# A change to a kernel

A Trainium2 kernel in raw Bass. Each change is traced through the code before it is run; then its result is given, and at the end why.

## The inputs

From the reference program:

~~~python
D_MODEL = 1024
BATCH = 1
SEQ = 2048
DEPTH = 1
CHUNK = 64
SB_BLOCK = 128
PLE_DIM = 256
MIX_WIDTH = D_MODEL
SB_WIDTH = MIX_WIDTH // 2
ML_WIDTH = MIX_WIDTH - SB_WIDTH
SB_HEADS = 8
SB_HEAD_DIM = SB_WIDTH // SB_HEADS
ML_HEADS = 4
ML_HEAD_DIM = ML_WIDTH // ML_HEADS
CONV_K = 4
EPS = 1e-6
SPLIT_SIZES = (SB_WIDTH, SB_WIDTH, SB_WIDTH, SB_WIDTH, ML_WIDTH, ML_WIDTH, ML_WIDTH, ML_WIDTH, ML_WIDTH, ML_HEADS, ML_HEADS)
N_IN = 4 * SB_WIDTH + 5 * ML_WIDTH + 2 * ML_HEADS
kernel_name = 'hybrid_stickbreaking_mlstm_block'
_drawn_inputs = setup_inputs
def setup_inputs(seed: int = 0) -> dict:
    key = jax.random.key(seed)
    ks = jax.random.split(key, 15)
    nrm = jax.random.normal
    f32 = jnp.float32
    return {
        'x': nrm(ks[0], (BATCH, SEQ, D_MODEL), f32),
        'p': nrm(ks[1], (DEPTH, BATCH, SEQ, PLE_DIM), f32),
        'pre_norm_w': 1.0 + 0.05 * nrm(ks[2], (DEPTH, D_MODEL), f32),
        'w_in': nrm(ks[3], (DEPTH, D_MODEL, N_IN), f32) * D_MODEL ** -0.5,
        'ml_conv_w': nrm(ks[4], (DEPTH, CONV_K, 2 * ML_WIDTH), f32) * CONV_K ** -0.5,
        'ml_conv_b': 0.02 * nrm(ks[5], (DEPTH, 2 * ML_WIDTH), f32),
        'ml_i_bias': 0.1 * nrm(ks[6], (DEPTH, ML_HEADS), f32),
        'ml_f_bias': jnp.linspace(3.0, 6.0, ML_HEADS, dtype=f32)[None, :] + 0.01 * nrm(ks[7], (DEPTH, ML_HEADS), f32),
        'sb_norm_w': 1.0 + 0.05 * nrm(ks[8], (DEPTH, SB_WIDTH), f32),
        'ml_norm_w': 1.0 + 0.05 * nrm(ks[9], (DEPTH, ML_WIDTH), f32),
        'w_out': nrm(ks[10], (DEPTH, MIX_WIDTH, D_MODEL), f32) * MIX_WIDTH ** -0.5,
        'post_norm_w': 1.0 + 0.05 * nrm(ks[11], (DEPTH, D_MODEL), f32),
        'ple_w_up': nrm(ks[12], (DEPTH, PLE_DIM, D_MODEL), f32) * PLE_DIM ** -0.5,
        'ple_w_gate': nrm(ks[13], (DEPTH, D_MODEL, D_MODEL), f32) * D_MODEL ** -0.5,
        'ple_b_gate': 0.02 * nrm(ks[14], (DEPTH, D_MODEL), f32),
    }
def setup_inputs(seed=0):
    import zlib
    import numpy as np
    out = dict(_drawn_inputs(seed))
    spreads = {}
    factors = {'ml_conv_b': 5.754, 'ml_i_bias': 64.0, 'ple_b_gate': 22.889}
    for name, (base, spread) in spreads.items():
        noise = np.random.default_rng([zlib.crc32(name.encode()), seed]).standard_normal(out[name].shape)
        drawn = base * np.exp(spread * noise) if base else spread * noise
        out[name] = __import__('jax').numpy.asarray(drawn.astype(out[name].dtype))
    for name, factor in factors.items():
        out[name] = (out[name] * factor).astype(out[name].dtype)
    return out
~~~

## The kernel

This version passes the check below. Parts that the changes do not touch are left out, as marked.

~~~python
from contextlib import ExitStack
import concourse.bass as bass
import concourse.mybir as mybir
P = 128
F32 = mybir.dt.float32
F32R = mybir.dt.float32r
BF16 = mybir.dt.bfloat16
ALU = mybir.AluOpType
ACT = mybir.ActivationFunctionType
AX = mybir.AxisListType
SEQ, D_MODEL, PLE = 2048, 1024, 256
SB_WIDTH, ML_WIDTH = 512, 512
SB_HEADS, SB_DIM = 8, 64
ML_HEADS, ML_DIM = 4, 128
# ... lines 15 to 18 left out
TOK = SEQ // P
KT = D_MODEL // P
GROUP = 512
TG = SEQ // GROUP
BANKS = 4
GATES = 2 * ML_HEADS
GATE_COL = 4 * SB_WIDTH + 5 * ML_WIDTH
EARLY = (0, 1, 2, 4, 5)
LATE = (6, 3, 8, 7)
GROUPS = len(EARLY)
MASKED = -1e30
BIG = 2.0 ** 100
LN_MAX = 40.0
def until(engine, semaphore, count):
# ... lines 33 to 39 stand in the diff
        sems = []
        def sem(name):
            sems.append(ctx.enter_context(nc.semaphore(name)))
            return sems[-1]
# ... lines 44 to 52 left out
        mean_eps = sb("a_mean_eps", [P, 2])
        rstd = sb("a_rstd", [P, 2])
# ... lines 55 to 62 stand in the diff
        stage_lo = [sb(f"stage_lo{i}", [P, GROUP], F32R) for i in range(2)]
        conv_in = [t[:, 0:GROUP + HALO].bitcast(F32) for t in stage_hi]
        conv_out = [t[:].bitcast(F32) for t in stage_lo]
        pt = [ctx.enter_context(nc.psum_tensor(f"a_pt{i}", [P, GROUP], F32)) for i in range(2)]
        po = [ctx.enter_context(nc.psum_tensor(f"a_po{i}", [P, GROUP], F32)) for i in range(BANKS)]
# ... lines 68 to 80 left out
        wg_loaded = sem("wg_loaded")
        w_hi_done = sem("w_hi_done")
# ... lines 83 to 88 stand in the diff
        stored = [sem(f"stored{i}") for i in range(BANKS)]
        staged_hi = [sem(f"staged_hi{i}") for i in range(2)]
# ... lines 91 to 123 left out
        block = ctx.enter_context(nc.Block())
        @block.gpsimd
        def _(pool):
# ... lines 127 to 132 stand in the diff
            for n in range(4):
                ks = slice(n * KT // 4, (n + 1) * KT // 4)
                pool.dma_start(w_raw[:, ks, :], w_view[:, ks, 0:GROUP]).then_inc(first_w_loaded[n], 16)
            with nc.allow_non_contiguous_dma("eight gate columns"):
                pool.dma_start(wg_raw[:], w_view[:, :, GATE_COL:GATE_COL + GATES]).then_inc(wg_loaded, 16)
            with pool.Fori(0, TOK // 2) as n:
                for i in range(2):
# ... lines 140 to 142 left out
                    nc.gpsimd.tensor_tensor(m, mean_sq[:, i:i + 1], eps[:], ALU.add).then_inc(mean_eps_done, 1)
                    pool.wait_ge(mean_eps_done, 2 * n + (i + 1))
                    nc.gpsimd.tensor_tensor(rstd[:, i:i + 1], m, minus_half[:], ALU.pow).then_inc(rstd_done, 1)
            for g, columns in enumerate(EARLY[1:] + LATE[:1]):
                pool.wait_ge(w_lo_done, (g + 1) * KT)
                pool.dma_start(w_raw[:], w_view[:, :, columns * GROUP:(columns + 1) * GROUP]).then_inc(w_loaded, 16)
        @block.sync
        def _(sp):
# ... lines 151 to 154 left out
            def store_qk(n, t, rows, cols):
                i = t % 2
                sp.wait_ge(staged_hi[i], 2 * n + (t // 2 + 1))
                sp.dma_start(qk_hi[rows, cols], stage_hi[i][:, 0:GROUP].bitcast(F32)).then_inc(stored_hi[i], 16)
                sp.wait_ge(evacuated[t], n + 2)
                sp.dma_start(qk_lo[rows, cols], stage_lo[i][:].bitcast(F32)).then_inc(stored_lo[i], 16)
            def store_v(m, t):
                i, n = t % 2, m + 2 * TG
                rows = bass.ds((m * BANKS + t) * P, P)
# ... lines 164 to 196 left out
            for m in range(TG):
                for t in range(TG):
                    store_qk(m + TG, t, slice((m + TG) * P, (m + TG + 1) * P), slice(t * GROUP, (t + 1) * GROUP))
# ... lines 200 to 206 left out
            for m in range(2 * TG):
                for t in range(TG):
                    sp.wait_ge(staged[t], m + 2)
# ... lines 210 to 218 stand in the diff
            sp.wait_ge(u_stored, 16 * 2 * TOK)
        @block.scalar
        def _(act):
# ... lines 222 to 227 left out
            def high(q, j):
                for h in range(2):
                    act.wait_ge(xpose_done, 8 * q + (2 * j + h + 1))
                    nc.scalar.copy(uT_hi[:, 4 * h:4 * h + 4, bass.ds((4 * q + j) * P, P)],
                                   pt[h][:].rearrange("p (k t) -> p k t", k=4)).then_inc(u_hi_done, 1)
            def split(g, ks=range(KT)):
                if g > 0:
                    act.wait_ge(w_loaded, 16 * g)
                for k in ks:
# ... lines 237 to 242 left out
                    nc.scalar.copy(w_hi[:, k, :], w_raw[:, k, :]).then_inc(w_hi_done, 1)
# ... lines 244 to 250 left out
            def evacuate_conv(g):
                def silu(m, t):
                    act.wait_ge(tap_done, TG * CONV_K * m + CONV_K * (TG * TG * (g - 3) + t + 3))
                    act.wait_ge(stored[t], 16 * m + (16 * ((g - 3) * TG + 1)))
                    nc.scalar.activation(stage[t], conv_out[t % 2], ACT.Silu).then_inc(staged[t], 1)
                def tile(m, t):
                    act.wait_ge(out_ready, 4 * m + (16 * g + t + 2))
                    act.wait_ge(halo_done, TG * m + (TG * TG * (g - 3) + t + 1))
                    nc.scalar.copy(conv_in[t % 2][:, HALO:], po[t][:]).then_inc(evacuated[t], 1)
# ... lines 260 to 280 left out
            last_tiles(first_tile, lambda ks: split(1, ks))
            for g, evacuate in ((1, evacuate_hi(1, 1.0)),
# ... lines 283 to 294 stand in the diff
                              (tap_done, 2 * CONV_K)] +
                             [(s, 1) for s in evacuated + staged] +
                             [(s, 16) for s in stored + stored_hi + stored_lo]):
# ... lines 298 to 304 left out
            def low(q, j):
                for h in range(2):
                    dve.wait_ge(u_hi_done, 8 * q + (2 * j + h + 1))
                    hi = uT_hi[:, 4 * h:4 * h + 4, bass.ds((4 * q + j) * P, P)].bitcast(F32)
                    nc.vector.tensor_tensor(uT_lo[:, 4 * h:4 * h + 4, bass.ds((4 * q + j) * P, P)],
                                            pt[h][:].rearrange("p (k t) -> p k t", k=4), hi,
                                            ALU.subtract).then_inc(u_lo_done, 1)
            def split(g, ks=range(KT)):
                for k in ks:
                    dve.wait_ge(w_hi_done, KT * g + (k + 1))
                    nc.vector.tensor_tensor(w_lo[:, k, :], w_raw[:, k, :], w_hi[:, k, :].bitcast(F32),
                                            ALU.subtract).then_inc(w_lo_done, 1)
# ... lines 317 to 324 left out
            def convolve(g):
                def tile(m, t):
# ... lines 327 to 341 left out
                    for j in range(1, CONV_K):
                        dve.wait_ge(tap_done, TG * CONV_K * m + (CONV_K * (n + 2) + j))
                        nc.vector.scalar_tensor_tensor(out=out, in0=x_in_[:, j:j + GROUP], scalar=w[j], in1=out,
                                                       op0=ALU.mult, op1=ALU.add).then_inc(tap_done, 1)
# ... lines 346 to 362 left out
            last_tiles(first_tile, lambda ks: split(1, ks))
            for g, evacuate in ((1, evacuate_lo(1, 1.0)),
# ... lines 365 to 372 stand in the diff
                        dve.wait_ge(stored_hi[i], 16 * (6 * TG + 1))
                        dve.wait_ge(stored_lo[i], 16 * (6 * TG + 1))
# ... lines 375 to 382 stand in the diff
            def turn(q, j):
                i = j % 2
                pe.wait_ge(x_read, 4 * q + (j + 3))
                for h in range(2):
                    pe.wait_ge(u_lo_done, 8 * q + (2 * j + h + 3))
                    for k in range(4):
                        mm = pe.transpose(pt[h][:, k * P:(k + 1) * P],
                                          xn[i][:, (4 * h + k) * P:(4 * h + k + 1) * P], ident[:])
                    mm.then_inc(xpose_done, 1)
            def first_tile(q, j):
                pe.wait_ge(evacuated[j], q + 1)
                pe.wait_ge(u_lo_done, 8 * q + (8 + 4))
                final = isinstance(q, int) and 4 * q + j == 4 * TG - 1
                for k in range(KT):
                    pe.wait_ge(w_lo_done, k + 1)
                    for n, (w_part, u_part) in enumerate(PARTS):
                        w, u = (w_hi, w_lo)[w_part], (uT_hi, uT_lo)[u_part]
                        mm = pe.matmul(po[j][:], w[:, k, j * P:(j + 1) * P], u[:, k, bass.ds(q * GROUP, GROUP)],
                                       start=(k == 0 and n == 0), stop=(k == KT - 1 and n == 2))
                    if final and k < KT - 1:
                        mm.then_inc(w_used, 1)
                mm.then_inc(out_ready, 1)
# ... lines 405 to 412 left out
            def group(g, transposed):
                for m in range(TG):
                    for t in range(BANKS):
                        pe.wait_ge(evacuated[t], TG * g + (m + 1))
                        first, final = (m, t) == (0, 0), (m, t) == (TG - 1, BANKS - 1)
                        for k in range(KT):
                            if first:
                                pe.wait_ge(w_lo_done, KT * g + (k + 1))
                            for n, (w_part, u_part) in enumerate(PARTS):
                                w, u = (w_hi, w_lo)[w_part], (uT_hi, uT_lo)[u_part]
# ... lines 423 to 427 left out
                                mm = pe.matmul(po[t][:], lhsT, rhs, start=(k == 0 and n == 0),
                                               stop=(k == KT - 1 and n == 2))
                            if final and k < KT - 1:
                                mm.then_inc(w_used, 1)
                        mm.then_inc(out_ready, 1)
            group(1, True)
            group(2, False)
# ... lines 435 to 452 stand in the diff
        def sem(name):
            return ctx.enter_context(nc.semaphore(name))
        def psum(name, shape):
            return ctx.enter_context(nc.psum_tensor(name, shape, F32))
        BUFS, YS, PARTS, QS, US = 12, 4, 3, 3, 3
# ... lines 458 to 523 left out
        consts_ready = sem("b_consts_ready")
        q_loaded = [sem(f"q_loaded{s}") for s in range(QS)]
        k_loaded = [sem(f"k_loaded{s}") for s in range(2)]
        v_loaded = [sem(f"b_v_loaded{s}") for s in range(2)]
# ... lines 528 to 560 left out
        def load_q(sp, n):
            head, group = groups[n]
            rows, cols, s = (slice(head * SB_DIM, (head + 1) * SB_DIM), slice(group * GROUP, (group + 1) * GROUP),
                             n % QS)
            for tile, part in ((qst_hi, qk_hi), (qst_lo, qk_lo)):
                sp.dma_start(tile[s][0:SB_DIM, :].bitcast(F32), part[rows, cols]).then_inc(q_loaded[s], 16)
                sp.dma_start(tile[s][SB_DIM:, :].bitcast(F32), part[rows, cols]).then_inc(q_loaded[s], 16)
        def load_k(sp, head, cols, loaded):
            rows = slice(SB_WIDTH + head * SB_DIM, SB_WIDTH + (head + 1) * SB_DIM)
            sp.dma_start(kst[head % 2][0:SB_DIM, cols].bitcast(F32), qk_hi[rows, cols]).then_inc(loaded, 16)
            sp.dma_start(kst[head % 2][SB_DIM:, cols].bitcast(F32), qk_lo[rows, cols]).then_inc(loaded, 16)
        def load_v(sp, head, tiles, loaded):
            rows = v_pair[head:head + 1, tiles.start * P:tiles.stop * P, :, :]
            sp.dma_start(v[head % 2][:, tiles, :].bitcast(F32), rows.rearrange("a (j p) b d -> p (a j) (b d)", p=P))\
                .then_inc(loaded, 16)
        def load_u(sp, f):
            sp.dma_start(u_in[f % US][:].bitcast(F32), u_pair[f % TOK]).then_inc(u_loaded[f % US], 16)
        H = ML_HEADS
        R = H * TOK
# ... lines 580 to 588 left out
        def _(pool):
# ... lines 590 to 595 left out
            nc.gpsimd.affine_select(out=ident_b[:], in_=ident_b[:], compare_op=ALU.not_equal, fill=1.0, base=0,
                                    pattern=[[-1, P]], channel_multiplier=1).then_inc(consts_ready, 1)
            nc.gpsimd.affine_select(out=future[:], in_=future[:], compare_op=ALU.is_gt, fill=MASK, base=0,
                                    pattern=[[-1, P]], channel_multiplier=1).then_inc(consts_ready, 1)
            nc.gpsimd.affine_select(out=ident[:], in_=ident[:], compare_op=ALU.not_equal, fill=1.0, base=0,
                                    pattern=[[-1, P]], channel_multiplier=1).then_inc(consts_ready, 1)
# ... lines 602 to 606 left out
            def split(m):
# ... lines 608 to 610 left out
                until(pool, av_done, m - PARTS + 1)
                nc.gpsimd.tensor_copy(hi[:, cols], raw).then_inc(hi_done, 1)
                pool.wait_ge(hi_done, m + 1)
                nc.gpsimd.tensor_tensor(lo[:, cols], raw, hi[:, cols].bitcast(F32), ALU.subtract).then_inc(lo_done, 1)
            def mlstm_constants():
                for t in (ml.ident, g.m_before, ml.ident_b, ml.hidden, ml.sel, ml.state):
                    nc.gpsimd.memset(t[:], 0.0).then_inc(g.zeroed, 1)
                nc.gpsimd.memset(g.one[:], 1.0).then_inc(g.consts_ready, 1)
                pool.wait_ge(g.zeroed, 6)
                for t in (ml.ident, ml.ident_b):
                    nc.gpsimd.affine_select(out=t[:], in_=t[:], compare_op=ALU.not_equal, fill=1.0, base=0,
# ... lines 622 to 629 stand in the diff
                    nc.gpsimd.memset(ml.vx[s][:, :, ML_DIM:ML_V], 1.0).then_inc(g.consts_ready, 1)
            for n in range(STEPS):
# ... lines 632 to 638 left out
        def _(sp):
# ... lines 640 to 648 left out
            def load_late_w(n):
                until(sp, late_w_lo_done, KT * (n - 1))
                cols = slice(LATE[n] * GROUP, (LATE[n] + 1) * GROUP)
                sp.dma_start(w_raw[:], w_view[:, :, cols]).then_inc(late_w_loaded, 16)
            def load_mlstm(c):
                sp.wait_ge(late_stored[0], 16 * ((len(LATE) - 1) * TOK // 2 + 1))
                sp.wait_ge(late_stored[1], 16 * ((len(LATE) - 1) * TOK // 2 + 1))
                rows = slice(c * P, (c + 1) * P)
# ... lines 657 to 661 left out
            def step(n):
# ... lines 663 to 691 left out
                if n == heads[SB_HEADS - 1] + V_LAG + 2:
                    sp.wait_ge(av_done, heads[SB_HEADS - 1])
                    for c in range(2):
                        sp.dma_start(ml.qk[c], ml_t[:, c * P:(c + 1) * P].rearrange("(j p) t -> p j t", p=P))\
                            .then_inc(ml.qk_loaded[c], 16)
                for k in range(4, KT):
                    if n == LATE_STEPS + (k - 4) // 2 + 1:
# ... lines 699 to 706 stand in the diff
                            .then_inc(g.f_loaded, 16)
                    sp.dma_start(g.i_row[:], rows[0]).then_inc(g.i_loaded, 16)
                    for h in range(H):
                        sp.dma_start(g.bias[h * TOK:(h + 1) * TOK, 0:1], ml_i_bias[0:1, h:h + 1].broadcast_to([TOK, 1]))\
# ... lines 711 to 731 stand in the diff
                sp.wait_ge(y_stored[s], 16 * len(groups) // 2)
                sp.wait_ge(late_stored[s], 16 * TILES // 2)
        @block.tensor
        def _(pe):
            def free_turned(slot):
                if slot >= 2:
                    kind, n = turnings[slot - 2]
                    if kind == "gates":
                        pe.wait_ge(g.dve, GATE_READ[n])
                    else:
                        pe.wait_ge(aT_done if kind == "job" else o_read, n + 1)
            def turn(m):
# ... lines 744 to 747 left out
                for r in range(r0, 4):
                    mm = pe.transpose(turned[slot % 2][:, r * P:(r + 1) * P], buf[(tile + r) % BUFS][:, key:key + P],
                                      ident[:])
                mm.then_inc(turned_done, 1)
# ... lines 752 to 784 left out
            def turn_o(m):
                if m in ends:
# ... lines 787 to 790 left out
                    for r in range(4):
                        mm = pe.transpose(turned[slot % 2][:, r * P:(r + 1) * P], o_sb[k % 2][:, r * P:(r + 1) * P],
                                          ident[:])
                    mm.then_inc(o_turned, 1)
            def project(n):
# ... lines 796 to 800 left out
                for i in passes:
                    k, part = i // 3, i % 3
# ... lines 803 to 849 left out
        def _(act):
# ... lines 851 to 880 left out
            def split_w(n):
                for late_n in range(1, len(LATE)):
                    for k in range(KT):
                        if n == split_step(late_n, k) + 1:
# ... lines 885 to 889 left out
                            nc.scalar.copy(w_hi[:, k, :], w_raw[:, k, :]).then_inc(late_w_hi_done, 1)
            def split_w_out(k):
                act.wait_ge(ml.norm_w_loaded, 32)
# ... lines 893 to 896 left out
            def gates_exp(n):
                if n == 21:
                    act.wait_ge(g.dve, 1)
                    nc.scalar.activation(g.sp_row[:], g.f_row[:], ACT.Exp).then_inc(g.act, 1)
# ... lines 901 to 909 left out
                if n == 41:
                    act.wait_ge(g.dve, 14)
                    nc.scalar.activation(g.carry_row[:], g.m_row[:], ACT.Exp, bias=g.m_col[:, 0:1], scale=-1.0)\
                        .then_inc(g.act, 1)
# ... lines 914 to 919 stand in the diff
                    carry_over(n - C_LAG)
                if has(n - R_LAG):
# ... lines 922 to 934 left out
        def _(dve):
            def scan(u):
# ... lines 937 to 944 left out
                nc.vector.tensor_tensor_scan(down, y[u % YS][:, 1:keys][:, ::-1], down, b[:, keys - 1:keys],
                                             ALU.add, ALU.subtract).then_inc(log_done, 1)
# ... lines 947 to 955 left out
            def seed(u):
                if not units[u][5]:
# ... lines 958 to 960 left out
                    nc.vector.tensor_tensor(last_key, carry[:, before:before + 1], last_key, ALU.subtract)\
                        .then_inc(seed_done, 1)
            def add_o(m):
                if m in ends:
                    k = ends.index(m)
                    dve.wait_ge(o_turned, k + 1)
                    until(dve, y_stored[k % 2], k // 2 * 16)
                    nc.vector.tensor_reduce(y_out[k % 2][:], turned[slot_of_out[k] % 2][:]
# ... lines 969 to 976 stand in the diff
                    dve.wait_ge(g.act, 2)
                    nc.vector.scalar_tensor_tensor(out=g.sp_row[:], in0=g.sp_row[:], scalar=LN_MAX, in1=g.f_row[:],
                                                   op0=ALU.min, op1=ALU.max).then_inc(g.dve, 1)
                if n == 25:
                    dve.wait_ge(g.dve, 2)
# ... lines 982 to 988 stand in the diff
                if n == 27:
                    dve.wait_ge(g.dve, 4)
# ... lines 991 to 996 left out
                if n == 34:
                    dve.wait_ge(g.dve, 6)
                    dve.wait_ge(g.zeroed, 2)
                    for h in range(H):
# ... lines 1001 to 1009 left out
                if n == 36:
                    dve.wait_ge(g.dve, 9)
                    nc.vector.tensor_tensor(g.chunk_decay[:], g.m_before[:], g.neg_m_end[:], ALU.add)\
                        .then_inc(g.dve, 2)
                if n == 39:
# ... lines 1015 to 1017 left out
                    nc.vector.tensor_scalar(ml.neg_m_row[:], g.a_max[:], g.m_col[:, 0:1], -1.0, ALU.max, ALU.mult)\
                        .then_inc(g.dve, 1)
                if n == 40:
# ... lines 1021 to 1026 stand in the diff
                    nc.vector.tensor_copy(ml.cols[:, 0:KEY, :, :].rearrange("p q h c -> p (q h c)"),
                                          bank[:, 0:KEY * R]).then_inc(g.dve, 1)
                    nc.vector.tensor_scalar_mul(ml.cols[:, KEY, :, :].rearrange("p h c -> p (h c)"),
                                                bank[:, KEY * R:(KEY + 1) * R], ML_SCALE).then_inc(g.dve, 1)
                    nc.vector.tensor_copy(ml.decay[:].rearrange("p h c -> p (h c)"), bank[:, 4 * R:5 * R])\
                        .then_inc(g.dve, 1)
            def split_w(n):
                for late_n in range(1, len(LATE)):
                    for k in range(KT):
                        if n == split_step(late_n, k) + 2:
                            dve.wait_ge(late_w_hi_done, KT * (late_n - 1) + k + 1)
                            nc.vector.tensor_tensor(w_lo[:, k, :], w_raw[:, k, :], w_hi[:, k, :].bitcast(F32),
                                                    ALU.subtract).then_inc(late_w_lo_done, 1)
            def split_w_out(k):
                dve.wait_ge(ml.norm_w_loaded, 32)
# ... lines 1042 to 1058 left out
def split_weights(nc, tiles, raw, hi, lo, loaded, hi_done, lo_done):
    N = len(raw)
    every = range(len(tiles))
    def load(sp, ks=every):
# ... lines 1063 to 1065 left out
    def high(act, ks=every):
        for k in ks:
            act.wait_ge(loaded[k % N], 16 * (k // N + 1))
            nc.scalar.copy(hi[k], raw[k % N][:, 0:D_MODEL]).then_inc(hi_done, 1)
    def low(dve, ks=every):
        for k in ks:
            dve.wait_ge(hi_done, k + 1)
            nc.vector.tensor_tensor(lo[k], raw[k % N][:, 0:D_MODEL], hi[k].bitcast(F32), ALU.subtract)\
                .then_inc(lo_done, 1)
# ... lines 1075 to 1080 stand in the diff
            return ctx.enter_context(nc.sbuf_tensor(name, shape, dt))
        H = ML_HEADS
        self.ident = sb("c_ident", [P, P])
        self.minus_half = sb("c_minus_half", [P, SB_HEADS + H])
# ... lines 1085 to 1093 stand in the diff
        self.decay = sb("c_decay", [P, H, TOK])
        self.state = sb("c_state", [P, H, ML_V + 3])
        self.vx = [sb(f"c_vx{s}", [P, H, ML_V + 3]) for s in range(2)]
# ... lines 1097 to 1099 left out
        self.norm_w_loaded = ctx.enter_context(nc.semaphore("c_norm_w_loaded"))
        self.qk_loaded, self.v_loaded, self.gates_loaded = (
            [ctx.enter_context(nc.semaphore(f"{name}{s}")) for s in range(2)]
            for name in ("c_qk_loaded", "c_v_loaded", "c_gates_loaded"))
class GateRows:
    def __init__(self, nc, ctx):
        def row(name, shape):
            return ctx.enter_context(nc.sbuf_tensor(name, shape, F32))
        def sem(name):
            return ctx.enter_context(nc.semaphore(name))
        H = ML_HEADS
        R = H * TOK
        self.bias = row("g_bias", [R, 2])
        self.i_row = row("g_i", [R, P])
        self.f_row = row("g_f", [R, P])
# ... lines 1115 to 1119 left out
        self.carry_row = row("g_carry", [R, P])
        self.floor_row = row("g_floor", [R, P])
        self.key_row = row("g_key", [R, P])
        self.m_col = row("g_m_col", [R, 2])
        self.ends = row("g_ends", [1, 2, H, TOK])
        self.m_before = row("g_m_before", [1, H, TOK])
        self.neg_m_end = row("g_neg_m_end", [1, H, TOK])
        self.chunk_decay = row("g_chunk_decay", [1, H, TOK])
        self.one = row("g_one", [1, P])
# ... lines 1129 to 1138 stand in the diff
        def sb(name, shape, dt=F32):
            return ctx.enter_context(nc.sbuf_tensor(name, shape, dt))
        def sem(name):
            return ctx.enter_context(nc.semaphore(name))
        def psum(name, shape):
            return ctx.enter_context(nc.psum_tensor(name, shape, F32))
        H, DV = ML_HEADS, ML_V
        ident, ident_b, hidden, sel, minus_half, eps = ml.ident, ml.ident_b, ml.hidden, ml.sel, ml.minus_half, ml.eps
        neg_m, cols, decay, state, vx = ml.neg_m, ml.cols, ml.decay, ml.state, ml.vx
        qk, gates = ml.qk, ml.gates
        qk_loaded, v_loaded, gates_loaded = ml.qk_loaded, ml.v_loaded, ml.gates_loaded
# ... lines 1150 to 1154 left out
        update = psum("c_update", [P, 2, 256])
# ... lines 1156 to 1553 left out
def layer_embedding(nc, p, ple_b_gate, residual, result, gate_hi, gate_lo, up_lo, ring, ring_loaded, tiles, h_stored):
    with ExitStack() as ctx:
        def sb(name, shape, dt=F32):
            return ctx.enter_context(nc.sbuf_tensor(name, shape, dt))
        def sem(name):
            return ctx.enter_context(nc.semaphore(name))
# ... lines 1560 to 1562 left out
        LOADS = 4
# ... lines 1564 to 1576 left out
        w_lo_done = sem("d_w_lo_done")
# ... lines 1578 to 1582 left out
        stored = [sem(f"d_stored{s}") for s in range(2)]
# ... lines 1584 to 1635 left out
        def _(pe):
# ... lines 1637 to 1647 left out
            def multiply(n, j, first):
                t, s = LOADS * n + j, j % 2
                until(pe, lo_done, 3 * t + 3)
                for b in range(4):
# ... lines 1652 to 1657 left out
                    for k in ks:
                        if first:
                            pe.wait_ge(w_lo_done, k + 1)
                        for i, (a, w) in enumerate(((hT_lo, w_hi), (hT_hi, w_lo), (hT_hi, w_hi))):
                            mm = pe.matmul(product[b][:], a[s][:, k, :], w[k][:, half],
# ... lines 1663 to 1690 left out
        def _(dve):
# ... lines 1692 to 1699 left out
            def step(n, j):
# ... lines 1701 to 1709 left out
                for b in range(2):
                    half = slice(b * GROUP, (b + 1) * GROUP)
# ... lines 1712 to 1716 left out
                nc.vector.tensor_tensor(gate[s][:], gate[s][:], h_in[j % LOADS][:], ALU.add).then_inc(sum_done, 1)
            low(0, 0)
            split_lo(dve)
            dve.wait_ge(bias_loaded, 16)
# ... lines 1721 to 1728 stand in the diff
    proj_n = scratch("proj_n", [SEQ, len(LATE) * GROUP])
# ... lines 1730 to 1737 stand in the diff
            return ctx.enter_context(nc.sbuf_tensor(name, shape, dt))
        w_raw = sb("w_raw", [P, KT, GROUP])
# ... lines 1740 to 1747 stand in the diff
        kst_or_w = spare[:, 4 * D_MODEL:6 * D_MODEL]
        v_or_qk = sb("v_or_qk", [P, TOK, 2 * SB_DIM], F32R)
        qk_slots = [v_or_qk[:, n * KT:(n + 1) * KT, :].rearrange("p j t -> p (j t)").bitcast(F32) for n in range(2)]
        ring_loaded = [ctx.enter_context(nc.semaphore(f"ring_loaded{n}")) for n in range(6)]
        ple_tiles = [w[k * P:(k + 1) * P, :] for w in (ple_w_gate[0], ple_w_up[0]) for k in range(w.shape[0] // P)]
        h_stored = [ctx.enter_context(nc.semaphore(f"h_stored{n}")) for n in range(2)]
        w_out_tiles = [w_out[0][k * P:(k + 1) * P, :] for k in range(KT)]
        ml = MlstmBuffers(nc, ctx, qk_slots)
        raw = w_raw[:].rearrange("p k n -> p (k n)")
# ... lines 1757 to 1763 stand in the diff
                    sp.dma_start(ml.norm_w[:, n * KT // 2:(n + 1) * KT // 2], w.rearrange("a (k p) -> p (a k)", p=P))\
                        .then_inc(ml.norm_w_loaded, 16)
# ... lines 1766 to 1772 stand in the diff
        layer_embedding(nc, p[0, 0], ple_b_gate, residual, out[0], w_out_hi, w_out_lo, up_lo, ring, ring_loaded,
                        ple_tiles, h_stored)
# ... lines 1775 to 1789 left out
~~~

## The check

Each version is built for the chip and then run in the instruction-level simulator with its race detector on. The run must end, and the outputs must be finite and agree with the reference within bounds. A version can fail by a data race, a semaphore race, a deadlock, NaN or inf, wrong values, a read of memory that it has not written, or a refusal by the build. The simulator fills memory that was never written with NaN and refuses most reads of bytes that still belong to an earlier tile. The race detector takes semaphore waits and drains, with what follows from them, as order. Queue order serves between TensorE's matmuls and transposes, except in the row-tile case below; on another engine it does not order a compute instruction's write after an earlier compute instruction's read, whatever the distance. It also counts as data races, when nothing orders them, two engines on one PSUM bank and 32-partition quadrant, reads included; two matmuls from different row tiles of one tiling mode into one bank and quadrant; and two Pool instructions in which different Q7 cores both read or both write the same 16 partitions, the cores being counted from each operand's start partition. A wait on an engine's compute instruction covers its earlier compute instructions. Most reads of SBUF or PSUM bytes last written under another tensor's name are refused, padding included.

## Change 1, to the kernel above

~~~diff
--- before.py
+++ after.py
@@ -33,7 +33,7 @@
     if not isinstance(count, int) or count > 0:
         engine.wait_ge(semaphore, count)
 def input_projection(nc, x, pre_norm_w, w_in, conv_w, conv_b, w_raw, w_hi, w_lo, qk_hi, qk_lo, v_pair, ml_t, u_pair,
-                     gates_t):
+                     gates_t, gates_stored):
     with ExitStack() as ctx:
         def sb(name, shape, dt=F32):
             return ctx.enter_context(nc.sbuf_tensor(name, shape, dt))
@@ -55,8 +55,8 @@
         uT_hi = sb("uT_hi", [P, KT, SEQ], F32R)
         uT_lo = sb("uT_lo", [P, KT, SEQ], F32R)
         wg_raw = sb("wg_raw", [P, KT, GATES])
-        wg_hi = sb("wg_hi", [P, KT, GATES], F32R)
-        wg_lo = sb("wg_lo", [P, KT, GATES], F32R)
+        wg_pair = sb("wg_pair", [P, KT, 2 * GATES], F32R)
+        wg_hi = sb("wg_hi", [P, KT, 2 * GATES], F32R)
         stage = [x_in[i // 2][:, i % 2 * GROUP:(i % 2 + 1) * GROUP] for i in range(BANKS)]
         HALO = CONV_K - 1
         stage_hi = [sb(f"stage_hi{i}", [P, GROUP + HALO + 1], F32R) for i in range(2)]
@@ -83,6 +83,7 @@
         w_lo_done = sem("w_lo_done")
         wg_hi_done = sem("wg_hi_done")
         wg_lo_done = sem("wg_lo_done")
+        wg_zeroed = sem("wg_zeroed")
         w_used = sem("w_used")
         out_ready = sem("out_ready")
         evacuated = [sem(f"evacuated{i}") for i in range(BANKS)]
@@ -127,6 +128,7 @@
             nc.gpsimd.memset(minus_half[:], -0.5).then_inc(half_ready, 1)
             nc.gpsimd.memset(eps[:], EPS).then_inc(half_ready, 1)
             nc.gpsimd.memset(ident[:], 0.0).then_inc(half_ready, 1)
+            nc.gpsimd.memset(wg_hi[:, :, GATES:].bitcast(F32), 0.0).then_inc(wg_zeroed, 1)
             pool.wait_ge(half_ready, 3)
             nc.gpsimd.affine_select(out=ident[:], in_=ident[:], compare_op=ALU.not_equal, fill=1.0, base=0,
                                     pattern=[[-1, P]], channel_multiplier=1).then_inc(ident_ready, 1)
@@ -210,9 +212,9 @@
                     sp.dma_start(ml_t[m * P:(m + 1) * P, t * GROUP:(t + 1) * GROUP], stage[t]).then_inc(stored[t], 16)
             for t in range(TG):
                 sp.wait_ge(evacuated[t], GROUPS * TG + 2)
-                sp.dma_start(gates_t[:, t * GROUP:(t + 1) * GROUP], stage[t][0:GATES, :]).then_inc(stored[t], 16)
+                sp.dma_start(gates_t[:, t * GROUP:(t + 1) * GROUP], w_raw[0:2 * GATES, t, :]).then_inc(gates_stored, 16)
             for t in range(BANKS):
-                sp.wait_ge(stored[t], 16 * ((GROUPS - 3) * TG + 2))
+                sp.wait_ge(stored[t], 16 * ((GROUPS - 3) * TG + 1))
             for i in range(2):
                 sp.wait_ge(stored_hi[i], 16 * (6 * TG + 1))
                 sp.wait_ge(stored_lo[i], 16 * (6 * TG + 1))
@@ -283,12 +285,13 @@
                                 (2, evacuate_hi(2, 1.0)), (3, evacuate_conv(3)), (4, evacuate_conv(4))):
                 if g == 2:
                     act.wait_ge(wg_loaded, 16)
-                    nc.scalar.copy(wg_hi[:], wg_raw[:]).then_inc(wg_hi_done, 1)
+                    nc.scalar.copy(wg_pair[:, :, 0:GATES], wg_raw[:]).then_inc(wg_hi_done, 1)
+                    nc.scalar.copy(wg_hi[:, :, 0:GATES], wg_raw[:]).then_inc(wg_hi_done, 1)
                 whole_group(act.Fori, evacuate, lambda ks: split(g + 1, ks))
             for t in (1, 3):
                 act.wait_ge(out_ready, 16 * GROUPS + (t + 2))
-                act.wait_ge(stored[t], 16 * ((GROUPS - 3) * TG + 1))
-                nc.scalar.copy(stage[t][0:GATES, :], po[t][0:GATES, :]).then_inc(evacuated[t], 1)
+                act.wait_ge(w_lo_done, (GROUPS + 1) * KT)
+                nc.scalar.copy(w_raw[0:2 * GATES, t, :], po[t][0:2 * GATES, :]).then_inc(evacuated[t], 1)
         @block.vector
         def _(dve):
             for s, count in ([(x_read, 1), (x_read, 1), (u_lo_done, 4), (w_used, KT - 1), (out_ready, 1),
@@ -365,8 +368,8 @@
                                 (2, evacuate_lo(2, 1.0)), (3, convolve(3)), (4, convolve(4))):
                 if g == 2:
                     dve.wait_ge(wg_hi_done, 1)
-                    nc.vector.tensor_tensor(wg_lo[:], wg_raw[:], wg_hi[:].bitcast(F32), ALU.subtract)\
-                        .then_inc(wg_lo_done, 1)
+                    nc.vector.tensor_tensor(wg_pair[:, :, GATES:], wg_raw[:], wg_pair[:, :, 0:GATES].bitcast(F32),
+                                            ALU.subtract).then_inc(wg_lo_done, 1)
                 if g == 3:
                     dve.wait_ge(conv_w_loaded, 16 * (CONV_K + 1))
                     for i in range(2):
@@ -375,8 +378,8 @@
                 whole_group(dve.Fori, evacuate, lambda ks: split(g + 1, ks))
             for t in (0, 2):
                 dve.wait_ge(out_ready, 16 * GROUPS + (t + 2))
-                dve.wait_ge(stored[t], 16 * ((GROUPS - 3) * TG + 1))
-                nc.vector.tensor_copy(stage[t][0:GATES, :], po[t][0:GATES, :]).then_inc(evacuated[t], 1)
+                dve.wait_ge(w_lo_done, (GROUPS + 1) * KT)
+                nc.vector.tensor_copy(w_raw[0:2 * GATES, t, :], po[t][0:2 * GATES, :]).then_inc(evacuated[t], 1)
         @block.tensor
         def _(pe):
             PARTS = ((1, 0), (0, 1), (0, 0))
@@ -435,18 +438,19 @@
             with pe.Fori(3, GROUPS) as g:
                 group(g, True)
             pe.wait_ge(wg_lo_done, 1)
+            pe.wait_ge(wg_hi_done, 2)
+            pe.wait_ge(wg_zeroed, 1)
             for t in range(TG):
                 pe.wait_ge(evacuated[t], TG * GROUPS + 1)
                 for k in range(KT):
-                    for n, (w_part, u_part) in enumerate(PARTS):
-                        w, u = (wg_hi, wg_lo)[w_part], (uT_hi, uT_lo)[u_part]
-                        mm = pe.matmul(po[t][0:GATES, :], w[:, k, :], u[:, k, t * GROUP:(t + 1) * GROUP],
-                                       start=(k == 0 and n == 0), stop=(k == KT - 1 and n == 2))
+                    for n, (w, u) in enumerate(((wg_hi, uT_lo), (wg_pair, uT_hi))):
+                        mm = pe.matmul(po[t][0:2 * GATES, :], w[:, k, :], u[:, k, t * GROUP:(t + 1) * GROUP],
+                                       start=(k == 0 and n == 0), stop=(k == KT - 1 and n == 1))
                 mm.then_inc(out_ready, 1)
         return sems
 def attention_and_projection(nc, qk_hi, qk_lo, v_pair, u_pair, w_view, w_raw, w_hi, w_lo, spare, kst_or_w, v_or_qk, ml,
                              w_out_tiles, w_out_hi, w_out_lo, ml_t, y_rows, proj_n, ml_i_bias, ml_f_bias,
-                             gates_t, neg_m_rows, other_loads, ended):
+                             gates_t, gates_stored, neg_m_rows, other_loads, ended):
     with ExitStack() as ctx:
         def sb(name, shape, dt=F32):
             return ctx.enter_context(nc.sbuf_tensor(name, shape, dt))
@@ -622,8 +626,12 @@
                                             pattern=[[-1, P]], channel_multiplier=1).then_inc(g.consts_ready, 1)
                 nc.gpsimd.affine_select(out=ml.hidden[:], in_=ml.hidden[:], compare_op=ALU.is_ge, fill=MASKED, base=0,
                                         pattern=[[0, 2], [1, P]], channel_multiplier=-1).then_inc(g.consts_ready, 1)
-                nc.gpsimd.affine_select(out=ml.sel[:], in_=ml.sel[:], compare_op=ALU.not_equal, fill=1.0, base=0,
-                                        pattern=[[-1, H], [0, P]], channel_multiplier=1).then_inc(g.consts_ready, 1)
+                for part in range(M_PARTS):
+                    if part:
+                        pool.wait_ge(g.sel_ready, part)
+                    nc.gpsimd.affine_select(out=ml.sel[:], in_=ml.sel[:], compare_op=ALU.not_equal, fill=1.0,
+                                            base=-part * H, pattern=[[-1, H], [0, P]], channel_multiplier=1)\
+                        .then_inc(g.sel_ready, 1)
                 nc.gpsimd.memset(ml.minus_half[:], -0.5).then_inc(g.consts_ready, 1)
                 nc.gpsimd.memset(ml.eps[:], EPS).then_inc(g.consts_ready, 1)
                 for s in range(2):
@@ -699,8 +707,11 @@
                         sp.wait_ge(w_out_lo_done, k - 3)
                         load_w_out(k)
             def load_gates():
-                rows = gates_t.rearrange("(g h) (c t) -> g (h c) t", g=2, t=P)
+                sp.wait_ge(gates_stored, 16 * TG)
+                rows = gates_t.rearrange("(g h) (c t) -> g (h c) t", g=4, t=P)
                 sp.dma_start(g.f_row[:], rows[1]).then_inc(g.f_loaded, 16)
+                sp.dma_start(g.carry_row[:], rows[3]).then_inc(g.f_loaded, 16)
+                sp.dma_start(g.floor_row[:], rows[2]).then_inc(g.i_loaded, 16)
                 with nc.allow_non_contiguous_dma("eight biases"):
                     for h in range(H):
                         sp.dma_start(g.bias[h * TOK:(h + 1) * TOK, 1:2], ml_f_bias[0:1, h:h + 1].broadcast_to([TOK, 1]))\
@@ -711,21 +722,21 @@
                             .then_inc(g.i_loaded, 16)
             load_k(sp, 0, slice(0, GROUP), k_start_loaded)
             load_q(sp, 0)
-            load_u(sp, 0)
             load_v(sp, 0, slice(0, 4), v_start_loaded)
             load_q(sp, 1)
-            load_u(sp, 1)
             load_k(sp, 0, slice(GROUP, SEQ), k_loaded[0])
             load_v(sp, 0, slice(4, TOK), v_loaded[0])
-            load_q(sp, 2)
-            load_u(sp, 2)
-            load_k(sp, 1, slice(0, SEQ), k_loaded[1])
-            load_v(sp, 1, slice(0, TOK), v_loaded[1])
-            load_gates()
             for n in range(STEPS):
+                if n == 4:
+                    load_q(sp, 2)
+                    load_gates()
+                if n == 12:
+                    load_k(sp, 1, slice(0, SEQ), k_loaded[1])
+                if n == 16:
+                    load_v(sp, 1, slice(0, TOK), v_loaded[1])
                 if n == GATE_PE[2]:
-                    sp.wait_ge(g.dve, 13)
-                    sp.dma_start(neg_m_rows, ml.neg_m_row[:]).then_inc(ml.neg_m_stored, 16)
+                    sp.wait_ge(g.parts, 5)
+                    sp.dma_start(neg_m_rows.rearrange("a r t -> r a t"), ml.neg_m_parts[:]).then_inc(ml.neg_m_stored, 16)
                     other_loads(sp)
                 step(n)
             for s in range(2):
@@ -914,6 +925,8 @@
                 if n == 42:
                     act.wait_ge(g.dve, 15)
                     nc.scalar.activation(g.floor_row[:], g.floor_row[:], ACT.Exp).then_inc(g.act, 1)
+            for f in range(US):
+                load_u(act, f)
             act.preload_act_table_set("natural_log_exp_and_others")
             for n in range(STEPS):
                 if has(n - C_LAG):
@@ -969,8 +982,13 @@
                                             .rearrange("p (r b d) -> p r d b", r=4, b=2), AX.X, ALU.add)\
                         .then_inc(o_read, 1)
             def gates(n):
+                if n == 19:
+                    dve.wait_ge(g.f_loaded, 16 * (H + 2))
+                    nc.vector.tensor_tensor(g.f_row[:], g.f_row[:], g.carry_row[:], ALU.add).then_inc(g.sum, 1)
+                    dve.wait_ge(g.i_loaded, 16 * (H + 2))
+                    nc.vector.tensor_tensor(g.i_row[:], g.i_row[:], g.floor_row[:], ALU.add).then_inc(g.sum, 1)
                 if n == 20:
-                    dve.wait_ge(g.f_loaded, 16 * (H + 1))
+                    dve.wait_ge(g.sum, 1)
                     nc.vector.tensor_scalar(g.f_row[:], g.f_row[:], g.bias[:, 1:2], -1.0, ALU.add, ALU.mult)\
                         .then_inc(g.dve, 1)
                 if n == 24:
@@ -982,7 +1000,7 @@
                     nc.vector.tensor_tensor_scan(g.neg_b[:], g.sp_row[:], g.sp_row[:], 0.0, ALU.add, ALU.bypass)\
                         .then_inc(g.dve, 1)
                 if n == 26:
-                    dve.wait_ge(g.i_loaded, 16 * (H + 1))
+                    dve.wait_ge(g.sum, 2)
                     dve.wait_ge(g.dve, 3)
                     nc.vector.scalar_tensor_tensor(out=g.a_row[:], in0=g.i_row[:], scalar=g.bias[:, 0:1],
                                                    in1=g.neg_b[:], op0=ALU.add, op1=ALU.add).then_inc(g.dve, 1)
@@ -1021,6 +1039,17 @@
                     nc.vector.tensor_scalar(g.m_row[:], g.a_max[:], g.m_col[:, 0:1], None, ALU.max).then_inc(g.dve, 1)
                     dve.wait_ge(g.dve, 14)
                     nc.vector.tensor_tensor(g.floor_row[:], g.neg_b[:], g.m_row[:], ALU.subtract).then_inc(g.dve, 1)
+                if n in (41, 42, 43):
+                    part = n - 41
+                    if part:
+                        dve.wait_ge(g.parts, 2 * part)
+                    else:
+                        dve.wait_ge(g.dve, 13)
+                    nc.vector.tensor_copy(ml.neg_m_parts[:, part, :], ml.neg_m_row[:]).then_inc(g.parts, 1)
+                    if part < M_PARTS - 1:
+                        dve.wait_ge(g.parts, 2 * part + 1)
+                        nc.vector.tensor_tensor(ml.neg_m_row[:], ml.neg_m_row[:], ml.neg_m_parts[:, part, :],
+                                                ALU.subtract).then_inc(g.parts, 1)
                 if n == 47:
                     dve.wait_ge(g.pe, 3)
                     bank = turned[slot_of_gate[2] % 2]
@@ -1075,6 +1104,7 @@
     return load, high, low
 ML_V = ML_DIM + 1
 A, CARRY, FLOOR, KEY = range(4)
+M_PARTS = 3
 class MlstmBuffers:
     def __init__(self, nc, ctx, qk_slots):
         def sb(name, shape, dt=F32):
@@ -1085,9 +1115,10 @@
         self.eps = sb("c_eps", [P, SB_HEADS + H])
         self.ident_b = sb("c_ident_b", [P, P], BF16)
         self.hidden = sb("c_hidden", [P, 2, P], BF16)
-        self.sel = sb("c_sel", [H, H, P])
+        self.sel = sb("c_sel", [M_PARTS * H, H, P], BF16)
         self.neg_m_row = sb("c_neg_m_row", [H * TOK, P])
-        self.neg_m = sb("c_neg_m", [H, SEQ])
+        self.neg_m_parts = sb("c_neg_m_parts", [H * TOK, M_PARTS, P], BF16)
+        self.neg_m = sb("c_neg_m", [M_PARTS * H, SEQ], BF16)
         self.neg_m_stored = ctx.enter_context(nc.semaphore("neg_m_stored"))
         self.neg_m_loaded = ctx.enter_context(nc.semaphore("neg_m_loaded"))
         self.cols = sb("c_cols", [P, 4, H, TOK])
@@ -1129,10 +1160,13 @@
         self.i_loaded = sem("g_i_loaded")
         self.f_loaded = sem("g_f_loaded")
         self.dve = sem("g_dve")
+        self.sum = sem("g_sum")
         self.act = sem("g_act")
         self.pe = sem("g_pe")
         self.zeroed = sem("c_zeroed")
         self.consts_ready = sem("c_consts_ready")
+        self.sel_ready = sem("c_sel_ready")
+        self.parts = sem("g_parts")
 def mlstm_and_output_projection(nc, ml, x, w_hi, w_lo, post_norm_w, ml_t, proj_n, y_rows,
                                 residual, ring, ring_loaded, ring_tiles, h_stored):
     with ExitStack() as ctx:
@@ -1721,8 +1755,8 @@
             tile_steps(dve.Fori, step)
 def hybrid_block(nc, x, p, pre_norm_w, w_in, ml_conv_w, ml_conv_b, ml_i_bias, ml_f_bias, sb_norm_w, ml_norm_w,
                  w_out, post_norm_w, ple_w_up, ple_w_gate, ple_b_gate, out):
-    def scratch(name, shape):
-        return nc.dram_tensor(name, shape, F32, kind="Internal").ap()
+    def scratch(name, shape, dt=F32):
+        return nc.dram_tensor(name, shape, dt, kind="Internal").ap()
     qk_hi = scratch("qk_hi", [2 * SB_WIDTH, SEQ])
     qk_lo = scratch("qk_lo", [2 * SB_WIDTH, SEQ])
     ml_t = scratch("ml_t", [2 * ML_WIDTH, SEQ])
@@ -1730,8 +1764,8 @@
     v_pair = scratch("v_pair", [SB_HEADS, SEQ, 2, SB_DIM])
     u_pair = scratch("u_pair", [TOK, P, 2, KT, P])
     y_rows = scratch("y_rows", [SEQ, SB_WIDTH])
-    gates_t = scratch("gates_t", [GATES, SEQ])
-    neg_m_rows = scratch("neg_m_rows", [ML_HEADS * TOK, P])
+    gates_t = scratch("gates_t", [2 * GATES, SEQ])
+    neg_m_rows = scratch("neg_m_rows", [M_PARTS, ML_HEADS * TOK, P], BF16)
     residual = scratch("residual", [SEQ, D_MODEL])
     with ExitStack() as ctx:
         def sb(name, shape, dt=F32):
@@ -1740,8 +1774,9 @@
         w_split = sb("w_split", [P, 2, KT, GROUP], F32R)
         w_hi, w_lo = w_split[:, 0, :, :], w_split[:, 1, :, :]
         w_out_hi = w_split[:].rearrange("p a k n -> p (a k n)").rearrange("p (k n) -> p k n", k=KT)
+        gates_stored = ctx.enter_context(nc.semaphore("gates_stored"))
         ended = input_projection(nc, x[0], pre_norm_w, w_in[0], ml_conv_w[0], ml_conv_b, w_raw, w_hi, w_lo,
-                         qk_hi, qk_lo, v_pair, ml_t, u_pair, gates_t)
+                         qk_hi, qk_lo, v_pair, ml_t, u_pair, gates_t, gates_stored)
         spare = sb("spare", [P, KT * D_MODEL], F32R)
         w_out_lo = spare[:].rearrange("p (k n) -> p k n", k=KT)
         u_slots = [spare[:, k * D_MODEL:(k + 2) * D_MODEL] for k in (0, 2, 6)]
@@ -1757,7 +1792,7 @@
         ring = [raw[:, n * D_MODEL:(n + 1) * D_MODEL] for n in range(4)] + ml.gates
         def other_loads(sp):
             sp.wait_ge(ml.neg_m_stored, 16)
-            sp.dma_start(ml.neg_m[:], neg_m_rows.rearrange("(h c) t -> h (c t)", h=ML_HEADS))\
+            sp.dma_start(ml.neg_m[:], neg_m_rows.rearrange("a (h c) t -> (a h) (c t)", h=ML_HEADS))\
                 .then_inc(ml.neg_m_loaded, 16)
             with nc.allow_non_contiguous_dma("two norms' weights, a row tile in a column"):
                 for n, w in enumerate((sb_norm_w, ml_norm_w)):
@@ -1766,7 +1801,7 @@
         w_view = w_in[0].rearrange("(k p) n -> p k n", p=P)
         attention_and_projection(nc, qk_hi, qk_lo, v_pair, u_pair, w_view, w_raw, w_hi, w_lo, u_slots, kst_or_w,
                                  v_or_qk, ml, w_out_tiles, w_out_hi, w_out_lo, ml_t, y_rows, proj_n, ml_i_bias, ml_f_bias,
-                                 gates_t, neg_m_rows, other_loads, ended)
+                                 gates_t, gates_stored, neg_m_rows, other_loads, ended)
         mlstm_and_output_projection(nc, ml, x[0], w_out_hi, w_out_lo, post_norm_w, ml_t, proj_n, y_rows, residual,
                                     ring, ring_loaded, ple_tiles, h_stored)
         up_lo = v_or_qk[:].rearrange("p j t -> p (j t)").rearrange("p (k n) -> p k n", n=D_MODEL)
~~~

### Trace

1. The hunks, in order.
   - `gates_stored` becomes a parameter of `input_projection`.
   - `wg_lo` is replaced by `wg_pair`. `wg_pair` and `wg_hi` are `[128, 8, 16]` F32R. `wg_zeroed` is added, with a Pool memset of `wg_hi[:, :, 8:]`.
   - The gate stores read `w_raw[0:16, t, :]` and increment `gates_stored`. The final waits on `stored[t]` drop by 16.
   - ACT makes two copies, DVE writes the low half of `wg_pair`, and the evacuations go to `w_raw` behind `w_lo_done`.
   - PE runs two matmuls per `k` into 16 rows, with two extra waits.
   - `ml.sel` is built in three parts on `sel_ready`, leaving `consts_ready`.
   - `load_gates` waits on `gates_stored` and adds loads into `carry_row` and `floor_row`. The q, k, v and gate loads move to steps 4, 12 and 16, and the first three u loads move to ACT.
   - DVE adds the sums at step 19 and the `neg_m_parts` work at steps 41 to 43.
   - `sel`, `neg_m` and the DRAM `neg_m_rows` become BF16. `gates_t` has 16 rows.

2. Gate arithmetic. `wg_pair` is [hi | lo] and `wg_hi` is [hi | 0]. `(wg_hi, uT_lo)` gives rows 0-7 hi·lo and rows 8-15 zero. `(wg_pair, uT_hi)` adds hi·hi to rows 0-7 and lo·hi to rows 8-15. The sum of both halves is the old three-product result. Start is set at k=0, n=0 and stop at k=7, n=1, one group per bank, each 512 FP32 wide. With `g=4, h=4`, rows[0] and rows[1] are the high i and f, and rows[2] and rows[3] the low i and f. `carry_row` takes rows[3] and joins `f_row`; `floor_row` takes rows[2] and joins `i_row`. The pairing is right.

3. Are all bytes of both stationary operands written before PE reads them? The first copy gives `wg_hi_done` 1, which DVE awaits before it reads `wg_pair[:, :, 0:8]`. PE waits for `wg_lo_done` 1, `wg_hi_done` 2 and `wg_zeroed` 1. These cover both halves of both tensors. The zero has no rounding error under the F32R view.

4. Can an evacuation overwrite weights in `w_raw` that are still needed? The Pool loop issues five loads; the last, at g=4, follows `w_lo_done` 40. `split(5)` on DVE raises it to 48, and the new wait is `(5 + 1) * 8 = 48`. Each DVE subtract follows `w_hi_done`, hence the ACT copy, and that follows the DMA. So 48 covers the load and both readers, for t=0 through t=3. The destinations are disjoint `t` rows of one SBUF tensor, and each PSUM source is its own bank.

5. Counts at the end of phase one. `evacuated[t]` starts at 1, gains 4 × 5 = 20, and reaches 22 with the gate evacuation, equal to `GROUPS * TG + 2`. `out_ready` starts at 1, gains 80, and tile t makes it 82+t, equal to the wait. `stored[t]` starts at 16 and gains 8 × 16, which is 144 = `16 * (2 * 4 + 1)`. The lowered wait matches. Evacuation into `stage[t]` is gone, so its removed wait protected nothing else there.

6. The gate DMAs may now outlive the first block. Their source, `w_raw`, and their semaphore live in the outer context, and `gates_stored` is absent from the returned `sems`. Reading `gates_t` in phase two follows `sp.wait_ge(gates_stored, 64)`, which is 4 × 16 and covers all four stores. Is `w_raw` rewritten sooner? `load_late_w(1)` has `until(..., 0)`, thus no wait of its own, and it sits in `step(n)`. If that call came before step 4, nothing would order it behind the stores' reads: the Trainium skill's DMA page says that nothing orders DMAs across the 16 engines, and here the stores' 16 partitions and the load's 128 are split differently over them. The step number is in left-out lines. ACT's and DVE's `split_w` are scheduled by `split_step`, and the new w_hi must follow the projection passes that use the old one, which puts the split late; the load's place remains unseen. No printed line shows a conflict.

7. Moved input loads. `load_q(2)` fills slot 2 for the first time at step 4; `load_k(1)` and `load_v(1)` fill slot 1 for the first time at 12 and 16. Consumers wait on their load semaphores, and none of the moved lines adds a wait except `gates_stored`, whose stores were issued before. For `load_k(1)` and `load_v(1)`, a cycle would need SP to await head 1 before step 16, which no printed line does. The u loads on ACT increment `u_loaded[0..2]` once each, while later loads come from SP. Reuse of a slot requires that its projection used it, so the first consumer's wait precedes the next increment. `u_pair` was covered by `u_stored` before the block ended.

8. Gate sums. `f_loaded` gets f, carry and four biases: 6 × 16 = 96 = `16 * (H + 2)`. `i_loaded` is the same. Step 19 adds in place, giving `sum` 1 and 2; step 20 awaits 1 and step 26 awaits 2. Could the later write of `floor_row` at step 40 pass the early read? DVE already waited on `sum` 2 at step 26. ACT writes `carry_row` at step 41 after `g.dve` 14, which follows the step 20 wait on `sum` 1. Both reused rows are ordered.

9. The split of `neg_m_row`. Step 41 waits `dve` 13, copies (parts 1), waits 1, subtracts (2). Step 42 waits 2, copies (3), waits 3, subtracts (4). Step 43 waits 4 and copies (5). SP waits for 5. Three BF16 residuals carry about 24 bits, so the sum keeps FP32 accuracy. SP stalls at `GATE_PE[2]`, whose gate data needs the ACT exponential at step 42, so DVE's step 43 lies within reach of loads already issued; its exact value is left out.

10. Layout and selector. The SBUF side of the store is `[64, 3, 128]`, with dim 0 as the partitions, and the DRAM view matches. The load view `(a h) (c t)` has strides 8192 for a and 2048 for h, so they merge (4 × 2048 = 8192) into 12 rows of 2048. Row 4a+h is part a of head h. `sel` fills where `p - h - 4 * part == 0`, rows h, 4+h and 8+h. Part 0 follows `zeroed` 6; parts 1 and 2 await `sel_ready` 1 and 2. The matmul operands `sel` and `neg_m` are both BF16 over 12 partitions, and products with 1.0 accumulate in FP32.

11. `consts_ready` loses one increment. Could a waiter need the old total? The waits are in left-out lines. The increments for `one`, `ident`, `ident_b` and `hidden` precede the old `sel` increment, so a wait of up to 4 is unaffected in meaning. `sel` serves the following block, after Pool has ended this one. A wait for the full count is not printed.

12. Space. Phase one grows by 512 bytes per partition. Phase two shrinks: `sel` 2048 to 1024, `neg_m` 8192 to 4096, with 768 added. The phase-one total cannot be formed from the printed lines.

13. Weighing. No certain fault stands in the printed lines. The riskiest access is the outliving read of `w_raw[0:16, t, :]`; the wait for `gates_stored` 64 at step 4 closes it as long as `load_late_w(1)` comes later. Next is the reduced `consts_ready` count. The forecast is a pass, with a data race on `w_raw` as the leading alternative.

Verdict before the run: it passes the check (chance of passing: 77 in 100).

### Result

The version passed the check. It also gave the right result on a Trainium2 chip.

## Why change 1 passed

A near version failed with a data race:

~~~text
RaceCondition: Single-core race (core 0)
WRITE(spare) without proper synchronization with prior op READ(x_in0) that updates gates_stored to 16, but this WRITE only waited on gates_stored >= 0. Both are SDMA packets (numbered per (queue, engine) ring, over the whole run, in the order their producers registered them): prior is packets on HWDGE queue of SP (qSPDynamicHW) engines 0,1,2,3,4,5,6,7,8,9,10,11,12,13,14,15 (#182 on engine 0); current is packets on HWDGE queue of Activation (qActDynamicHW) engines 0,1,2,3,4,5,6,7,8,9,10,11,12,13,14,15 (#0 on engine 0): different DMA queues, and nothing but a waited semaphore orders packets acro [cut]
[cut]
~~~

From that version to this one:

~~~diff
--- before.py
+++ after.py
@@ -213,5 +213,5 @@
             for t in range(TG):
                 sp.wait_ge(evacuated[t], GROUPS * TG + 2)
-                sp.dma_start(gates_t[:, t * GROUP:(t + 1) * GROUP], stage[t][0:2 * GATES, :]).then_inc(gates_stored, 16)
+                sp.dma_start(gates_t[:, t * GROUP:(t + 1) * GROUP], w_raw[0:2 * GATES, t, :]).then_inc(gates_stored, 16)
             for t in range(BANKS):
                 sp.wait_ge(stored[t], 16 * ((GROUPS - 3) * TG + 1))
@@ -291,6 +291,6 @@
             for t in (1, 3):
                 act.wait_ge(out_ready, 16 * GROUPS + (t + 2))
-                act.wait_ge(stored[t], 16 * ((GROUPS - 3) * TG + 1))
-                nc.scalar.copy(stage[t][0:2 * GATES, :], po[t][0:2 * GATES, :]).then_inc(evacuated[t], 1)
+                act.wait_ge(w_lo_done, (GROUPS + 1) * KT)
+                nc.scalar.copy(w_raw[0:2 * GATES, t, :], po[t][0:2 * GATES, :]).then_inc(evacuated[t], 1)
         @block.vector
         def _(dve):
@@ -379,6 +379,6 @@
             for t in (0, 2):
                 dve.wait_ge(out_ready, 16 * GROUPS + (t + 2))
-                dve.wait_ge(stored[t], 16 * ((GROUPS - 3) * TG + 1))
-                nc.vector.tensor_copy(stage[t][0:2 * GATES, :], po[t][0:2 * GATES, :]).then_inc(evacuated[t], 1)
+                dve.wait_ge(w_lo_done, (GROUPS + 1) * KT)
+                nc.vector.tensor_copy(w_raw[0:2 * GATES, t, :], po[t][0:2 * GATES, :]).then_inc(evacuated[t], 1)
         @block.tensor
         def _(pe):
~~~

The gate stores can outlive the first block: SP no longer waits for them at its end, and `sp.wait_ge(gates_stored, 16 * TG)` comes only in `load_gates`, at `n == 4`. ACT starts the next block with `load_u(act, f)` for three slots and no wait on `gates_stored`.

The near version stored from `stage[t]`, a view of `x_in`. Those tensors belong to `input_projection`'s own context, and `spare`, allocated after that call, took over bytes of `x_in0`. The message names this pair: READ(x_in0) with `gates_stored`, WRITE(spare) from ACT's queue, packet #0 on engine 0. That this write is the first `load_u` is likely.

Here the source is `w_raw[0:2 * GATES, t, :]`. `w_raw` is allocated in `hybrid_block`'s context before the call and stays live, so `spare` cannot take its bytes. Evacuating there is safe because of `wait_ge(w_lo_done, (GROUPS + 1) * KT)`, a wait for 48: the last weights that the first block loads into `w_raw`, those of `LATE[0]`, have been loaded, copied and subtracted.

The deciding rule comes from the message: between different DMA queues, nothing but a waited semaphore orders packets. The next writer of `w_raw`, `load_late_w(1)`, has a wait count of 0. Its step is in left-out lines; the passing run shows no race there.

The trace in hindsight. The forecast was right. Step 6 decided it: the source now "live[s] in the outer context". It closed the real risk only in part, because no step sets ACT's unguarded `load_u` and `spare` against the freed `x_in` bytes; step 7 checks those loads only for their counts and for `u_pair`.

Recounted: 48, 22, 82+t, 144, 64, 96, five parts, 12 rows, 512 bytes.

Steps 6, 9, 10, 11 and 12 rested partly on left-out lines: the step of `load_late_w(1)`, the value of `GATE_PE[2]`, the matmul that reads `sel`, the waits on `consts_ready` and the space total. The pass settles these for this version: no race, no hang, no refusal and values within bounds.

To carry over. When a DMA's completion wait moves from the end of one block into the next, check that its SBUF source stays allocated, and check every queue that writes reused bytes before that wait, including loads moved to another engine.
